# A change to a kernel

A Trainium2 kernel in Tile. Each change is traced through the code before it is run; then its result is given, and at the end why.

## The inputs

From the reference program:

~~~python
D_MODEL = 1024
BATCH = 1
SEQ = 1024
DEPTH = 1
HEAD_DIM = 64
D_MIX = 2 * D_MODEL
A_HEADS = D_MIX // 4 // HEAD_DIM
A_WIDTH = A_HEADS * HEAD_DIM
A_PATTERNS = ((128, 1), (512, 4), (2048, 16))
B_WIDTH = D_MIX // 2
B_HEADS = B_WIDTH // HEAD_DIM
B_GROUPS = 2
B_STATE = 128
B_CONV = 4
B_CHUNK = 128
C_HEADS = D_MIX // 4 // HEAD_DIM
C_KV_HEADS = 2
C_REP = C_HEADS // C_KV_HEADS
C_WIDTH = C_HEADS * HEAD_DIM
C_KV_WIDTH = C_KV_HEADS * HEAD_DIM
C_WINDOW = 128
BAND_BLOCK = 128
NORM_EPS = 1e-6
A_COLS = 4 * A_WIDTH
B_CONV_CH = B_WIDTH + 2 * B_GROUPS * B_STATE
B_COLS = B_WIDTH + B_CONV_CH + B_HEADS
C_COLS = 2 * C_WIDTH + 2 * C_KV_WIDTH
IN_COLS = A_COLS + B_COLS + C_COLS
kernel_name = "hymba_dilated_ssd_sinkswa_trunk"
_drawn_inputs = setup_inputs
def setup_inputs(seed: int = 0) -> dict:
    key = jax.random.key(seed)
    ks = jax.random.split(key, 16)
    f32 = jnp.float32
    x = jax.random.normal(ks[0], (BATCH, SEQ, D_MODEL), f32)
    c = jax.random.normal(ks[1], (BATCH, D_MODEL), f32)
    ada_w = jax.random.normal(ks[2], (DEPTH, D_MODEL, 3 * D_MODEL), f32) * (0.5 * D_MODEL ** -0.5)
    ada_b = jax.random.normal(ks[3], (DEPTH, 3 * D_MODEL), f32) * 0.02
    pre_norm_w = 1.0 + 0.02 * jax.random.normal(ks[4], (DEPTH, D_MODEL), f32)
    post_norm_w = 1.0 + 0.02 * jax.random.normal(ks[5], (DEPTH, D_MODEL), f32)
    w_in = jax.random.normal(ks[6], (DEPTH, D_MODEL, IN_COLS), f32) * D_MODEL ** -0.5
    conv_w = jax.random.normal(ks[7], (DEPTH, B_CONV, B_CONV_CH), f32) * B_CONV ** -0.5
    conv_b = 0.02 * jax.random.normal(ks[8], (DEPTH, B_CONV_CH), f32)
    dt0 = jnp.exp(jax.random.uniform(ks[9], (DEPTH, B_HEADS), f32,
                                     math.log(1e-3), math.log(1e-1)))
    dt_bias = dt0 + jnp.log(-jnp.expm1(-dt0))
    a_log = jnp.log(jax.random.uniform(ks[10], (DEPTH, B_HEADS), f32, 1.0, 16.0))
    d_skip = 1.0 + 0.02 * jax.random.normal(ks[11], (DEPTH, B_HEADS), f32)
    ssm_norm_w = 1.0 + 0.02 * jax.random.normal(ks[12], (DEPTH, B_WIDTH), f32)
    sinks = 0.5 * jax.random.normal(ks[13], (DEPTH, C_HEADS), f32)
    w_out = jax.random.normal(ks[14], (DEPTH, D_MIX, D_MODEL), f32) * D_MIX ** -0.5
    return {"x": x, "c": c, "ada_w": ada_w, "ada_b": ada_b, "pre_norm_w": pre_norm_w,
            "post_norm_w": post_norm_w, "w_in": w_in, "conv_w": conv_w, "conv_b": conv_b,
            "dt_bias": dt_bias, "a_log": a_log, "d_skip": d_skip, "ssm_norm_w": ssm_norm_w,
            "sinks": sinks, "w_out": w_out}
def setup_inputs(seed=0):
    import zlib
    import numpy as np
    out = dict(_drawn_inputs(seed))
    spreads = {}
    factors = {'pre_norm_w': 6.903,
     'post_norm_w': 22.452,
     'conv_b': 64.0,
     'd_skip': 200.0,
     'ssm_norm_w': 200.0,
     'sinks': 200.0}
    for name, (base, spread) in spreads.items():
        noise = np.random.default_rng([zlib.crc32(name.encode()), seed]).standard_normal(out[name].shape)
        drawn = base * np.exp(spread * noise) if base else spread * noise
        out[name] = __import__('jax').numpy.asarray(drawn.astype(out[name].dtype))
    for name, factor in factors.items():
        out[name] = (out[name] * factor).astype(out[name].dtype)
    return out
~~~

## The kernel

This version passes the check below. Parts that the changes do not touch are left out, as marked.

~~~python
import math
from contextlib import ExitStack
import numpy as np
import concourse.bass as bass
import concourse.tile as tile
from concourse import bacc, bass_isa, mybir
from concourse.bass_utils import run_bass_kernel_spmd
from concourse.masks import make_identity
from concourse._compat import with_exitstack
F32 = mybir.dt.float32
F32R = mybir.dt.float32r
AF = mybir.ActivationFunctionType
ALU = mybir.AluOpType
PSUM = bass.MemoryType.PSUM
DRAM = bass.MemoryType.DRAM
P = 128
SEQ = 1024
DM = 1024
NT = SEQ // P
KT = DM // P
IN_COLS = 5904
QA, KA, VA, ZA = 0, 512, 1024, 1536
ZB, XS, BB, CB, DT = 2048, 3072, 4096, 4352, 4608
QC, ZC, KC, VC = 4624, 5136, 5648, 5776
NEG = -1.0e30
EPS = 1e-6
VW = 640
N_RELU = 8
# ... lines 29 to 33 left out
    def band(key, query):
        d = query[None, :] - key[:, None]
        return np.where((d >= 0) & (d <= 128), 0.0, NEG)
# ... lines 37 to 39 left out
    mult = ((d >= 0) & (d <= 128)).astype(np.int64) + ((d >= 0) & (d <= 512) & (d % 4 == 0))
# ... lines 41 to 44 left out
MASK_W = 512 + 1024
def fap(ap, off, dims):
    return bass.AP(tensor=ap.tensor, offset=ap.offset + off, ap=[list(ap.ap[0])] + [list(d) for d in dims])
def f32(ap):
    return ap.bitcast(F32)
@with_exitstack
def trunk_kernel(ctx: ExitStack, tc, x, c, ada_w, ada_b, pre_w, post_w, w_in, conv_w, conv_b,
# ... lines 52 to 54 left out
    const = ctx.enter_context(tc.tile_pool(name="const", bufs=1))
    dram = ctx.enter_context(tc.tile_pool(name="dram", bufs=1, space=DRAM))
    pp = ctx.enter_context(tc.tile_pool(name="pp", bufs=2, space=PSUM))
    pq_cm = tc.tile_pool(name="pq", bufs=2, space=PSUM)
    pq = pq_cm.__enter__()
    pa_cm = tc.tile_pool(name="pa", bufs=2, space=PSUM)
    pa = pa_cm.__enter__()
    def bank(tag="s"):
        if tag in ("pp", "pq"):
            t = (pp if tag == "pp" else pq).tile([P, 512], F32, tag=tag, name="pp")
        else:
            t = pa.tile([P, 512], F32, tag=tag, name="pa_" + tag)
        return t
    ident = const.tile([P, P], F32, name="ident")
    make_identity(nc, ident)
    ones = const.tile([P, P], F32, name="ones")
    dve.memset(ones, 1.0)
    mhalf = const.tile([P, 1], F32, name="mhalf")
    dve.memset(mhalf, -0.5)
    tri = const.tile([P, P], F32, name="tri")
    y_dram = [dram.tile([P, SEQ], F32, name=f"y_dram{i}") for i in range(16)]
    z_dram = [dram.tile([P, SEQ], F32, name=f"z_dram{i}") for i in range(8)]
    v_dram = dram.tile([SEQ, VW], F32, name="v_dram")
    l_dram = [dram.tile([4, SEQ], F32, name=f"l_dram{i}") for i in range(8)]
    m_dram = [dram.tile([2, SEQ], F32, name=f"m_dram{i}") for i in range(4)]
    r_dram = [dram.tile([2, SEQ], F32, name=f"r_dram{i}") for i in range(8)]
    ss_dram = [dram.tile([1, SEQ], F32, name=f"ss_dram{i}") for i in range(2)]
    rs_dram = [dram.tile([1, SEQ], F32, name=f"rs_dram{i}") for i in range(2)]
    at_dram = dram.tile([P, P], F32, name="at_dram")
    hpool_cm = tc.tile_pool(name="hpool", bufs=1)
    hpool = hpool_cm.__enter__()
    h_hi = [hpool.tile([P, SEQ], F32R, name=f"h_hi{i}") for i in range(KT)]
    h_lo = [hpool.tile([P, SEQ], F32R, name=f"h_lo{i}") for i in range(KT)]
    wpool_cm = tc.tile_pool(name="wpool", bufs=2)
    wpool = wpool_cm.__enter__()
    w_in_v = w_in[0].rearrange("(kt p) n -> p kt n", p=P)
    pin = tc.keep_in_program_order
    def load_raw(col0):
        raw = wpool.tile([P, KT, P], F32, tag="w_raw", name="w_raw")
        if isinstance(col0, tuple):
            for i, c0 in enumerate(col0):
                nc.sync.dma_start(raw[:, :, 64 * i:64 * i + 64], w_in_v[:, :, c0:c0 + 64])
        else:
            nc.sync.dma_start(raw, w_in_v[:, :, col0:col0 + P])
        return raw
    def split_w(raw, eng=None):
        hi = wpool.tile([P, KT, P], F32R, tag="w_hi", name="w_hi", bufs=3)
        lo = wpool.tile([P, KT, P], F32R, tag="w_lo", name="w_lo", bufs=3)
        i = act.copy(hi, raw), (eng or dve).tensor_tensor(lo, raw, f32(hi), op=ALU.subtract)
        return hi, lo, i
    def proj_step(ps, hi, lo, kt, halves=(0, 1), pinned=False):
        for i, (w, h) in enumerate(((hi, h_hi), (lo, h_hi), (hi, h_lo))):
            for b in halves:
                ins = pe.matmul(ps[b], w[:, kt, :], h[kt][:, b * 512:(b + 1) * 512],
                                start=(kt == 0 and i == 0), stop=(kt == KT - 1 and i == 2))
                if pinned:
                    pin(ins)
    ready = {}
    def prefetch(col0):
        if col0 is not None:
            ready[col0] = split_w(load_raw(col0))[:2]
    def proj_t(col0):
        if col0 not in ready:
            prefetch(col0)
        hi, lo = ready.pop(col0)
        ps = [bank("pp"), bank("pq")]
        for kt in range(KT):
            proj_step(ps, hi, lo, kt)
        return ps
    def proj_n(pieces, n, evac, slots=None):
        tiles = []
        for k0 in range(0, KT, 3):
            nk = min(3, KT - k0)
            raw = wpool.tile([P, 3, 328], F32, tag="w_raw", name="wn_raw")
# ... lines 129 to 133 left out
            hi = p_hi.tile([P, 3, 328], F32R, tag=t_hi, name="wn_hi", bufs=b_hi)
            act.copy(hi[:, :nk], raw[:, :nk])
            lo = p_lo.tile([P, 3, 328], F32R, tag=t_lo, name="wn_lo", bufs=b_lo)
# ... lines 137 to 148 left out
    def row_bcast(ap, n):
        return bass.AP(tensor=ap.tensor, offset=ap.offset, ap=[[0, P], [1, n]])
    st_cm = tc.tile_pool(name="startup", bufs=1)
    st = st_cm.__enter__()
    row_c = st.tile([8, P], F32, name="row_c")
    rows1 = st.tile([32, P], F32, name="rows1")
# ... lines 155 to 159 left out
    HALF = (slice(0, 512), slice(512, 1024))
    def chunk(name, tag):
        return st.tile([P, DM], F32, tag="rows_" + tag, name=name, bufs=4)
    x_rows, scales, shifts = [], [], []
    def load_x(half):
        for tt in range(4 * half, 4 * half + 4):
            x_rows.append(chunk("x_sb", "ac"[half]))
            nc.sync.dma_start(x_rows[tt], x_v[:, tt, :])
    def load_scale(half):
        scales.append([])
        for k in range(0, KT, 2):
            t = chunk("scale_w", "bd"[half]).rearrange("p (k n) -> p k n", k=2)
            nc.sync.dma_start(t, ada_v[:, k:k + 2, DM + 512 * half:DM + 512 * half + 512])
            scales[half] += [t[:, 0], t[:, 1]]
    first_cols = (BB, CB, XS)
    load_x(0)
    load_scale(0)
    first_raw = [load_raw(first_cols[n]) for n in range(2)] + [st.tile([P, KT, P], F32, name="w_raw3")]
    nc.sync.dma_start(first_raw[2], w_in_v[:, :, first_cols[2]:first_cols[2] + P])
    load_scale(1)
    load_x(1)
    for k in range(KT):
        shifts.append(chunk("shift_w", "ed"[k // 4]))
        nc.sync.dma_start(shifts[k], ada_v[:, k, 0:DM])
    rows2 = st.tile([68, P], F32, name="rows2")
    dsk = const.tile([8, 2], F32, name="dsk")
    dtb = const.tile([P, 16], F32, name="dtb")
    aneg = const.tile([P, 16], F32, name="aneg")
    sink_b = const.tile([P, 8], F32, name="sink_b")
    nc.sync.dma_start(rows2[0:48, :], conv_w[0].rearrange("k (t p) -> (k t) p", p=P))
    nc.sync.dma_start(rows2[48:60, :], conv_b.rearrange("o (t p) -> (o t) p", p=P))
    nc.sync.dma_start(rows2[60:68, :], ssm_w.rearrange("o (t p) -> (o t) p", p=P))
    nc.sync.dma_start(dsk, d_skip.rearrange("o (t h) -> (o t) h", h=2))
    raw3 = load_raw(XS + P)
    nc.sync.dma_start(tri, consts[:, MASK_W:])
# ... lines 195 to 197 left out
    ssq = st.tile([P, NT], F32, name="ssq")
    rstd = st.tile([P, NT], F32, name="rstd")
    def square(tt):
        sq_junk = st.tile([P, DM], F32, tag="sq_junk", name="sq_junk")
        pin(act.activation(sq_junk, x_rows[tt], AF.Square, scale=1.0 / math.sqrt(DM), accum_out=ssq[:, tt:tt + 1]))
        pin(pool.tensor_scalar(rstd[:, tt:tt + 1], ssq[:, tt:tt + 1], EPS, None, op0=ALU.add))
        pin(pool.tensor_tensor(rstd[:, tt:tt + 1], rstd[:, tt:tt + 1], mhalf, op=ALU.pow))
    def normalise(tt):
        pin(dve.tensor_scalar(x_rows[tt], x_rows[tt], rstd[:, tt:tt + 1], None, op0=ALU.mult))
    turned = {}
    def turn(half, j, tag):
        ps = turned[half, j] = bank(tag)
        for i in range(4):
            pin(pe.transpose(ps[:, i * P:(i + 1) * P], x_rows[4 * half + i][:, j * P:(j + 1) * P], ident))
    def scaled_hi(half, j):
        pin(act.activation(h_hi[j][:, HALF[half]], turned[half, j], AF.Identity, scale=sc[:, j:j + 1]))
    def scaled_lo(half, j):
        pin(dve.scalar_tensor_tensor(h_lo[j][:, HALF[half]], turned[half, j], sc[:, j:j + 1],
                                     f32(h_hi[j][:, HALF[half]]), op0=ALU.mult, op1=ALU.subtract))
    h_f = {}
    def exact(half, j):
        if j not in h_f:
            h_f[j] = chunk("h_f", "ba"[j // 4])
        pin(pool.tensor_tensor(h_f[j][:, HALF[half]], f32(h_hi[j][:, HALF[half]]), f32(h_lo[j][:, HALF[half]]),
                               op=ALU.add))
    def shifted_hi(j):
        pin(act.activation(h_hi[j], h_f[j], AF.Identity, bias=sh[:, j:j + 1]))
    def shifted_lo(j):
        pin(dve.scalar_tensor_tensor(h_lo[j], h_f[j], sh[:, j:j + 1], f32(h_hi[j]), op0=ALU.add, op1=ALU.subtract))
    c_one = st.tile([P, KT, 32], F32, name="c_one")
    acc = st.tile([P, 512], F32, name="mod_acc")
    ones2 = const.tile([P, 2], F32, name="ones2")
    sc = st.tile([P, KT], F32, name="sc")
    sh = st.tile([P, KT], F32, name="sh")
    def scale_products(half, ps, ks):
        for k in ks:
            pin(pe.matmul(ps[32 * (k % 4):32 * (k % 4) + 32], c_one[:, k, :], scales[half][k], start=(k < 4),
                          stop=(k >= 4), skip_group_check=True))
    def scale_sums(half):
        ps = bank()
        for i in range(4):
            pin(pe.matmul(ps[:, i:i + 1], acc[:, i * P:(i + 1) * P], ones[:, 0:1], start=(i == 0), stop=True,
                          skip_group_check=True))
        js = slice(4 * half, 4 * half + 4)
        pin(dve.tensor_tensor(sc[:, js], ps[:, 0:4], scale_b1[:, js], op=ALU.add))
        pin(dve.tensor_tensor(sc[:, js], sc[:, js], pre_c[:, js], op=ALU.mult))
    def shift_products(ps, ks):
        for k in ks:
            for part in range(2):
                g = 2 * part + k % 2
                pin(pe.matmul(ps[32 * g:32 * g + 32], c_one[:, k, :], shifts[k][:, HALF[part]], start=(k < 2),
                              stop=(k >= KT - 2), skip_group_check=True))
    def shift_sums():
        ps = bank()
        for i in range(4):
            pin(pe.matmul(fap(ps, i, [[4, 2]]), acc[:, i * P:(i + 1) * P], ones2, start=(i == 0), stop=True,
                          skip_group_check=True))
        pin(dve.tensor_tensor(sh, ps[:, 0:8], shift_b, op=ALU.add))
    cols2 = const.tile([P, 68], F32, name="cols2")
    d_c = const.tile([P, 8], F32, name="d_c")
    ssm_c = const.tile([P, 8], F32, name="ssm_c")
    rows3 = st.tile([8, P], F32, name="rows3")
    def columns2():
        pin(dve.tensor_scalar(rows3.rearrange("t (h p) -> t h p", h=2), fap(dsk, 0, [[1, 2], [0, 64]]), 0.5, None,
                              op0=ALU.mult))
        ps = bank()
        pin(pe.transpose(ps[:, 0:68], rows2, ident[:68, :68]))
        pin(pe.transpose(ps[:, 128:136], rows3, ident[:8, :8]))
        pin(act.copy(cols2, ps[:, 0:68]))
        pin(act.copy(d_c, ps[:, 128:136]))
        pin(dve.tensor_scalar(ssm_c, cols2[:, 60:68], 0.5, None, op0=ALU.mult))
    first_w = [[wpool.tile([P, KT, P], F32R, tag=t, name=t, bufs=3) for t in ("w_hi", "w_lo")] for _ in range(3)]
    def round_w(n, on, ks=slice(0, KT)):
        dst, src = first_w[n][0][:, ks], first_raw[n][:, ks]
        pin(act.copy(dst, src) if on is act else dve.tensor_copy(dst, src))
    def rest_w(n, ks=slice(0, KT)):
        pin(dve.tensor_tensor(first_w[n][1][:, ks], first_raw[n][:, ks], f32(first_w[n][0][:, ks]), op=ALU.subtract))
    def first_steps(half, n, *js):
        for j in js:
            proj_step(first_ps[n], *first_w[n], j, (half,), True)
    sh_w = [st.tile([P, P], F32, name=f"sh_w{n}") for n in range(3)]
    first_sh = const.tile([P, 8], F32, name="first_sh")
    first_shift = [(first_sh[:, n:n + 1], first_sh[:, 4 + n:5 + n]) for n in range(3)]
    def shift_of(n):
        for k in range(KT):
            if k == 0:
                pin(dve.tensor_scalar(sh_w[n], first_raw[n][:, 0], sh[:, 0:1], None, op0=ALU.mult))
            else:
                pin(dve.scalar_tensor_tensor(sh_w[n], first_raw[n][:, k], sh[:, k:k + 1], sh_w[n], op0=ALU.mult,
                                             op1=ALU.add))
    def shift_columns():
        ps = bank()
        for n in range(3):
            pin(pe.matmul(ps[:, n:n + 1], sh_w[n], ones[:, 0:1], start=(n == 0), stop=True, skip_group_check=True))
        pin(dve.tensor_copy(first_sh[:, 0:3], ps[:, 0:3]))
        for n, ct in enumerate((8, 10, 0)):
            pin(dve.scalar_tensor_tensor(first_sh[:, 4 + n:5 + n], first_sh[:, n:n + 1], cols2[:, 36 + ct:37 + ct],
                                         cols2[:, 48 + ct:49 + ct], op0=ALU.mult, op1=ALU.add))
    pin(act.activation(mhalf[:, 0:1], mhalf[:, 0:1], AF.Copy))
    pin(dve.memset(c_one, 0.0))
    pin(dve.memset(ones2, 0.0))
    pin(dve.memset(ones2[0:64, 0:1], 1.0))
    pin(dve.memset(ones2[64:128, 1:2], 1.0))
    warm = bank("pp")
    def constants(n):
        for _ in range(n):
            pin(pe.matmul(warm[:, 0:P], ones, ones, start=True, stop=True))
    constants(4)
    ps_c = bank("o")
    pin(pe.transpose(ps_c[:, :8], row_c, ident[:8, :8]))
    col_c = const.tile([P, 8], F32, name="col_c")
    pin(dve.tensor_copy(col_c, ps_c[:, :8]))
    c_th = st.tile([P, 8], F32, name="c_th")
    pin(act.activation(c_th, col_c, AF.Tanh, scale=0.5))
    c_act = const.tile([P, 8], F32, name="c_act")
    pin(dve.scalar_tensor_tensor(c_act, c_th, 1.0, col_c, op0=ALU.add, op1=ALU.mult))
    pin(dve.tensor_scalar(c_act, c_act, 0.5, None, op0=ALU.mult))
    pin(dve.tensor_copy(c_one[:, :, 0], c_act))
    constants(6)
    ps_r = bank("o")
    pin(pe.transpose(ps_r[:, :32], rows1, ident[:32, :32]))
    cols1 = const.tile([P, 32], F32, name="cols1")
    pin(dve.tensor_copy(cols1, ps_r[:, :32]))
    pre_c, shift_b = cols1[:, 0:8], cols1[:, 8:16]
    scale_b1 = const.tile([P, 8], F32, name="scale_b1")
    pin(dve.tensor_scalar(scale_b1, cols1[:, 16:24], 1.0, None, op0=ALU.add))
    for tt in range(4):
        square(tt)
        normalise(tt)
    constants(22)
    ps = bank()
    scale_products(0, ps, range(4))
    for j in range(4):
        turn(0, j, ("o", "pq")[j % 2])
    scale_products(0, ps, range(4, 8))
    pin(act.copy(acc, ps))
    constants(5)
    scale_sums(0)
    constants(8)
    first_ps = [[bank("pp"), None], [bank("pp"), None], [None, None]]
    ka, kb = slice(0, 4), slice(4, 8)
    round_w(0, dve, ka)
    scaled_hi(0, 0)
    scaled_lo(0, 0)
    scaled_hi(0, 1)
    rest_w(0, ka)
    scaled_lo(0, 1)
    for j in (2, 3):
        scaled_hi(0, j)
        scaled_lo(0, j)
    first_steps(0, 0, 0, 1, 2, 3)
    round_w(1, act)
    rest_w(1)
    round_w(2, act)
    round_w(0, dve, kb)
    rest_w(0, kb)
    rest_w(2)
    for j in range(4):
        exact(0, j)
    turn(0, 4, "pq")
    turn(0, 5, "pq")
    first_steps(0, 1, 0, 1, 2, 3)
    ps = bank()
    scale_products(1, ps, range(4))
    scale_products(1, ps, range(4, 8))
    pin(act.copy(acc, ps))
    first_ps[2][0] = bank("o")
    first_steps(0, 2, 0, 1)
    square(4)
    square(5)
    scale_sums(1)
    normalise(4)
    first_steps(0, 2, 2, 3)
    scaled_hi(0, 4)
    scaled_lo(0, 4)
    scaled_hi(0, 5)
    scaled_lo(0, 5)
    normalise(5)
    square(6)
    for n in range(3):
        first_steps(0, n, 4)
    turn(0, 6, "pq")
    scaled_hi(0, 6)
    scaled_lo(0, 6)
    square(7)
    normalise(6)
    for n in range(3):
        first_steps(0, n, 5)
    turn(0, 7, "pq")
    scaled_hi(0, 7)
    scaled_lo(0, 7)
    normalise(7)
    for n in range(3):
        first_steps(0, n, 6)
    for j in range(2):
        turn(1, j, "s")
        scaled_hi(1, j)
        scaled_lo(1, j)
    for j in range(4, 8):
        exact(0, j)
    for n in range(3):
        first_steps(0, n, 7)
    for n in range(2):
        first_ps[n][1] = bank("pq")
    ps = bank("o")
    shift_products(ps, range(4))
    for j in range(KT):
        if j < KT - 2:
            turn(1, j + 2, "s")
            scaled_hi(1, j + 2)
            scaled_lo(1, j + 2)
        exact(1, j)
        first_steps(1, 0, j)
        first_steps(1, 1, j)
        if j == 0:
            shift_products(ps, range(4, 8))
            pin(act.copy(acc, ps))
        elif j == 2:
            shift_sums()
        elif 3 <= j < 6:
            shift_of(j - 3)
        elif j == 6:
            columns2()
    first_ps[2][1] = bank("o")
    w3 = [wpool.tile([P, KT, P], F32R, tag=t, name=t, bufs=3) for t in ("w_hi", "w_lo")]
    pin(act.copy(w3[0], raw3))
    pin(dve.tensor_tensor(w3[1], raw3, f32(w3[0]), op=ALU.subtract))
    first_w.append(w3)
    for j in range(KT):
        first_steps(1, 2, j)
        if j == 0:
            shift_columns()
        shifted_hi(j)
        shifted_lo(j)
    first_ps.append([bank(), bank()])
    for j in range(KT):
        proj_step(first_ps[3], *w3, j, (0, 1), True)
    st_cm.__exit__(None, None, None)
    bp_cm = tc.tile_pool(name="bpool", bufs=2)
# ... lines 437 to 439 left out
    sink8 = const.tile([P, 8], F32, name="sink8")
    pin(dve.tensor_scalar(sink8, sink_b, 8.0, None, op0=ALU.mult))
    eps_c = const.tile([P, 1], F32, name="eps_c")
    dve.memset(eps_c, EPS)
    def conv_tile(ps, ct, dst, shift=None):
        raw = bp.tile([P, SEQ + 4], F32, tag="conv_raw", name="conv_raw")
        acc = dst
# ... lines 447 to 459 left out
        act.activation(th, acc, AF.Tanh, scale=0.5)
        dve.scalar_tensor_tensor(dst, th, 1.0, acc, op0=ALU.add, op1=ALU.mult)
    def gate_tile(pool_, tag, bufs, col0):
        ps = proj_t(col0)
        g = pool_.tile([P, SEQ], F32, tag=tag, name=tag, bufs=bufs)
        for b in range(2):
            hs = slice(b * 512, (b + 1) * 512)
            act.activation(g[:, hs], ps[b], AF.Tanh, scale=0.5)
            dve.scalar_tensor_tensor(g[:, hs], g[:, hs], 1.0, ps[b], op0=ALU.add, op1=ALU.mult)
        return g
    def conv_group(g, first=()):
        tiles = [("bc", 3, BB + g * P, 8 + g), ("bc", 3, CB + g * P, 10 + g)]
        tiles += [("xs", 5, XS + (4 * g + i) * P, 4 * g + i) for i in range(4)]
        res = []
        for i, (tag, bufs, col0, ct) in enumerate(tiles):
            for nxt in range(max(i, len(first)), min(i + 2, 6)):
                if tiles[nxt][2] not in ready:
                    prefetch(tiles[nxt][2])
            ps = first[i] if i < len(first) else proj_t(col0)
            res.append(bp.tile([P, SEQ], F32, tag=tag, name=tag, bufs=bufs))
            conv_tile(ps, ct, res[-1], first_shift[i] if i < 3 and first else None)
        return res[0], res[1], res[2:]
    prefetch(XS + 2 * P)
    grp0 = conv_group(0, first_ps)
    def small(name):
        t = bp.tile([P, NT, 16], F32, name=name, tag="sm_" + name, bufs=1)
        return t
    dt = small("dt")
    def evac_n1(tt, ps):
        v_st1 = bp.tile([P, 312], F32, tag="v_st1", name="v_st1", bufs=2)
        dve.tensor_copy(dt[:, tt, :], ps[:, 0:16])
        act.copy(v_st1, ps[:, 16:328])
        nc.scalar.dma_start(v_dram[tt * P:(tt + 1) * P, 0:312], v_st1)
    n1_slots = iter([((bp, "ab", 3), (bp, t, n)) for t, n in (("z2", 2), ("z2", 2), ("ssum", 1))])
    for _ in proj_n([(DT, 16), (VC, P), (VA, 184)], 328, evac_n1, n1_slots):
        pass
    def evac_n2(tt, ps):
        v_st2 = bp.tile([P, 328], F32, tag="v_st2", name="v_st2", bufs=2)
        act.copy(v_st2, ps[:, 0:328])
        nc.scalar.dma_start(v_dram[tt * P:(tt + 1) * P, 312:640], v_st2)
    n2 = proj_n([(VA + 184, 328)], 328, evac_n2)
    for _ in range(N2_FIRST):
        next(n2)
    dve.tensor_tensor(dt, dt, fap(dtb, 0, [[0, NT], [1, 16]]), op=ALU.add)
# ... lines 504 to 519 left out
    dve.tensor_tensor(dta, dt, fap(aneg, 0, [[0, NT], [1, 16]]), op=ALU.mult)
# ... lines 521 to 538 left out
    acum_t = bp.tile([P, P], F32, tag="acum_t", name="acum_t", bufs=1)
    act.copy(acum_t, ps_a3[:, 0:P])
    nc.sync.dma_start(at_dram, acum_t)
    def ssd_group(g, bt, ct, xs, fill):
        h0 = 8 * g
        bn = bp.tile([P, NT, P], F32, tag="bn", name="bn", bufs=1)
# ... lines 545 to 549 left out
        h = bp.tile([P, 512], F32, tag="h", name="h", bufs=1)
        for ch in range(NT):
            cs = slice(ch * P, (ch + 1) * P)
            ab = bp.tile([P, 8, P], F32, tag="ab", name="ab", bufs=3)
# ... lines 554 to 556 left out
            if ch:
                e = bp.tile([P, 4, P], F32, tag="e", name="e")
# ... lines 559 to 571 left out
            gm = bp.tile([P, P], F32, tag="gm", name="gm")
# ... lines 573 to 578 left out
            xdt = bp.tile([P, 8, 64], F32, tag="xdt", name="xdt")
            dve.tensor_tensor(xdt, ps_x8, fap(dt, ch * 16 + h0, [[1, 8], [0, 64]]), op=ALU.mult)
            if ch < NT - 1:
                xde = bp.tile([P, 8, 64], F32, tag="xde", name="xde")
# ... lines 583 to 608 left out
    def finish_group(g, xs):
        ssum = bp.tile([P, SEQ], F32, tag="ssum", name="ssum", bufs=1)
# ... lines 611 to 619 left out
        sr = bp.tile([P, SEQ], F32, tag="z2", name="sr", bufs=2)
        pool.partition_all_reduce(sr, ssum, P, bass_isa.ReduceOp.add)
        nc.gpsimd.dma_start(ss_dram[g], sr[0:1])
    def group_norm(g):
        st8 = const.tile([P, 8], F32, name=f"st8_{g}")
        nc.sync.dma_start(st8, ss_dram[g].rearrange("o (p j) -> (o p) j", j=8))
        dve.tensor_scalar(st8, st8, 1.0 / (4 * 512), EPS, op0=ALU.mult, op1=ALU.add)
        pool.tensor_tensor(st8, st8, fap(mhalf, 0, [[0, 8]]), op=ALU.pow)
        nc.sync.dma_start(rs_dram[g].rearrange("o (p j) -> (o p) j", j=8), st8)
    def z_tile(pool_, pr):
        g = gate_tile(pool_, "z2", 2, (ZA + pr * P) if pr < 4 else (ZC + (pr - 4) * P))
        nc.gpsimd.dma_start(z_dram[pr], g)
    def z_tiles(pool_, prs):
        for pr in prs:
            if pr is not None:
                z_tile(pool_, pr)
            yield
    def paced(it, counts):
        for n in counts:
            for _ in range(n):
                next(it, None)
            yield
    def fill_0():
        yield from paced(n2, [2, 2, 2, 2])
        yield from z_tiles(bp, [0, 1])
# ... lines 645 to 653 left out
    pt_cm = tc.tile_pool(name="pt", bufs=2, space=PSUM, reuse_waits="tile")
    pt = pt_cm.__enter__()
    ap_cm = tc.tile_pool(name="apool", bufs=1, reuse_waits="tile")
    ap = ap_cm.__enter__()
    masks = ap.tile([P, MASK_W], F32, tag="masks", name="masks")
    nc.sync.dma_start(masks, consts[:, 0:MASK_W])
    CL = 1024
    def small_bank():
        return pt.tile([P, 512], F32, tag="o", name="pt_o")
    def wide_bank():
        return pt.tile([P, 2, 512], F32, tag="s", name="pt_s")
    def v_near(pr):
        v = ap.tile([P, NT, P], F32, tag="v", name="v_near", bufs=3)
        col = max(pr - 3, 0) * P
        nc.sync.dma_start(v, v_dram.rearrange("(tt p) n -> p tt n", p=P)[:, :, col:col + P])
        return v
    def v_class(pr):
        v = ap.tile([P, NT, P], F32, tag="v", name="v_class", bufs=3)
        src = v_dram.rearrange("(kb p r) n -> p kb r n", p=P, r=4)
        for kb in range(2):
            nc.sync.dma_start(v[:, 4 * kb:4 * kb + 4, :], src[:, kb, :, (pr - 3) * P:(pr - 2) * P])
        return v
    qh, kh, kch, zh = {}, {}, {}, {}
    def split_half(ps, tag, bufs, grouped):
        hi = ap.tile([P, 512], F32R, tag=tag + "_hi", name=tag + "_hi", bufs=bufs)
        lo = ap.tile([P, 512], F32R, tag=tag + "_lo", name=tag + "_lo", bufs=bufs)
        if grouped:
            src = fap(ps, 0, [[P, 4], [1, 4], [4, 32]])
            dst = [fap(d, 0, [[P, 4], [32, 4], [1, 32]]) for d in (hi, lo)]
        else:
            src, dst = ps, (hi, lo)
        act.copy(dst[0], src)
        dve.tensor_tensor(dst[1], src, f32(dst[0]), op=ALU.subtract)
        return hi, lo
    def take_q(pr, b, ps):
        qh[pr, b] = split_half(ps, f"q{b}", 1, pr >= 4)
    def take_k(pr, b, ps):
        pair = split_half(ps, f"k{b}", 2 - b, False)
        for i in range(4 if pr < 4 else 1):
            kh[pr + i, b] = pair
        if pr >= 4:
            kch[pr, b] = []
            for x, name in zip(pair, (f"kc{b}_hi", f"kc{b}_lo")):
                y = ap.tile([P, 512], F32R, tag=name, name=name, bufs=2 - b)
                act.copy(y.rearrange("p (c m) -> p c m", c=4), fap(f32(x), 0, [[1, 4], [4, P]]))
                kch[pr, b].append(y)
    def take_z(pr, b, ps):
        if b == 0:
            zh[pr] = ap.tile([P, 2, 512], F32, tag="z", name="z")
        z = zh[pr][:, b]
        act.activation(z, ps, AF.Tanh, scale=0.5)
        dve.scalar_tensor_tensor(z, z, 1.0, ps, op0=ALU.add, op1=ALU.mult)
        nc.sync.dma_start(z_dram[pr][:, b * 512:(b + 1) * 512], z)
# ... lines 707 to 711 left out
    def prep(tile_):
        weights[tile_] = split_w(raws.pop(tile_, None) or load_raw(cols[tile_]))[:2]
    def half_steps(tile_, b):
        ps = bank("pp")
        hi, lo = weights[tile_]
        for kt in range(KT):
            proj_step({b: ps}, hi, lo, kt, (b,))
            if kt == KT - 1:
                take[tile_[0]](tile_[1], b, ps)
            yield
    duos = [(("q", pr + 1), ("z", pr + 4)) if pr < 3 else (("q", pr + 1), ("k", pr + 1)) for pr in range(7)]
    last_z = ("z", 7)
    def unit_steps(u):
# ... lines 725 to 738 left out
        else:
# ... lines 740 to 747 left out
            yield from half_steps(d[1], 1)
    def near(pr, s, off, kb, qb, n):
        k, q = kh[pr, kb // 4], qh[pr, qb // 4]
        for i, (kk, qq) in enumerate(((0, 0), (0, 1), (1, 0))):
            for r in range(2):
                rows = slice(64 * r, 64 * r + 64)
                pe.matmul(s[:, r, off:off + n * P], k[kk][rows, kb % 4 * P:kb % 4 * P + P],
                          q[qq][rows, qb % 4 * P:(qb % 4 + n) * P], start=(i == 0), stop=(i == 2),
                          skip_group_check=True)
    def classes(pr, b, part, s):
        k, q = kch[pr, b - part], qh[pr, b]
        for c_ in range(4):
            for i, (kk, qq) in enumerate(((0, 0), (0, 1), (1, 0))):
                for r in range(2):
                    rows = slice(64 * r, 64 * r + 64)
                    pe.matmul(fap(s[:, r], 32 * c_, [[P, 4], [1, 32]]), k[kk][rows, P * c_:P * (c_ + 1)],
                              fap(q[qq][rows], 32 * c_, [[P, 4], [1, 32]]), start=(i == 0), stop=(i == 2),
                              skip_group_check=True)
    def scores_near(pr, b):
        s1, s2 = wide_bank(), wide_bank()
        for i in range(2):
            near(pr, s1, 256 * i, 4 * b + i, 4 * b + i, 2)
        near(pr, s2, 0, 4 * b + 2, 4 * b + 2, 2)
        near(pr, s2, 256, 4 * b + 3, 4 * b + 3, 1)
        if b:
            near(pr, s2, 384, 3, 4, 1)
        return s1, s2
    def scores_class(pr, b):
        ss = [wide_bank() for _ in range(1 + b)]
        for part in range(1 + b):
            classes(pr, b, part, ss[part])
        return ss
    class Unit:
        def __init__(self, u):
            self.pr, self.b = divmod(u, 2)
            self.grouped = self.pr >= 4
            self.ls = None
            self.TW = CL + 512 * (1 + self.b)
            self.t = ap.tile([P, 2, self.TW], F32, tag=f"t{self.b}", name="t")
            if self.b == 0:
                pool.memset(self.t[:, :, 0:P], NEG)
        def masked(self, off, s, s_off, n, m_off):
            dims = [[256, n // 256], [1, 256]] if n > 256 and m_off < 512 else [[1, n]]
            rep = [[0, n // 256], [1, 256]] if n > 256 and m_off < 512 else [[1, n]]
            dve.tensor_tensor(fap(self.t, off, [[self.TW, 2], *dims]), fap(s, s_off, [[512, 2], *dims]),
                              fap(masks, m_off, [[0, 2], *rep]), op=ALU.add)
        def mask_near(self, s1, s2):
            nm = 256 if self.grouped else 0
            self.masked(P, s1, 0, 512, nm)
            self.masked(P + 512, s2, 0, 256, nm)
            self.masked(P + 768, s2, 256, P, nm)
            if self.b:
                self.masked(0, s2, 384, P, nm + P)
        def mask_class(self, ss):
            for part, s in enumerate(ss):
                self.masked(CL + 512 * part, s, 0, 512, 512 + 512 * part)
        def maxima(self):
            t, TW, b = self.t, self.TW, self.b
            mx = ap.tile([P, 2, 512], F32, tag="mx", name="mx")
# ... lines 807 to 817 left out
            self.mb = ap.tile([P, 2, 512], F32, tag="mb", name="mb")
            pool.partition_all_reduce(self.mb.rearrange("p h n -> p (h n)"), mx.rearrange("p h n -> p (h n)"), P,
                                      bass_isa.ReduceOp.max)
        def sub_near(self):
            for i in range(2):
                v = fap(self.t, P * i, [[self.TW, 2], [256, 4], [1, P]])
                dve.tensor_tensor(v, v, fap(self.mb, 0, [[512, 2], [P, 4], [1, P]]), op=ALU.subtract)
        def sub_class(self):
            v = fap(self.t, CL, [[self.TW, 2], [512, 1 + self.b], [1, 512]])
            dve.tensor_tensor(v, v, fap(self.mb, 0, [[512, 2], [0, 1 + self.b], [1, 512]]), op=ALU.subtract)
        def exp(self, part):
            v = self.t[:, :, slice(0, CL) if part == "near" else slice(CL, self.TW)]
            act.activation(v, v, AF.Exp, scale=0.125)
        def exp_near(self):
            self.sub_near()
            self.exp("near")
        def exp_class(self):
            self.sub_class()
            self.exp("class")
        def add_near(self):
            t, TW = self.t, self.TW
            self.ls = ap.tile([P, 2, 512], F32, tag="z", name="ls")
            prev, own = (fap(t, P * i, [[TW, 2], [256, 4], [1, P]]) for i in range(2))
            dve.tensor_tensor(fap(self.ls, 0, [[512, 2], [P, 4], [1, P]]), prev, own, op=ALU.add)
        def add_class(self):
            dve.tensor_tensor(self.ls, self.ls, self.t[:, :, CL + 512:CL + 1024], op=ALU.add)
        def values(self, vn, vc):
# ... lines 845 to 852 left out
            for part in range(1 + b if self.grouped else 0):
                for c_ in range(4):
                    mm.append((32 * c_, vc[:, 4 * (b - part) + c_], CL + 512 * part + 32 * c_))
            def at(a, where):
                return a[:, where] if isinstance(where, slice) else fap(a, where, [[P, 4], [1, 32]])
            for i, (dst, v, src) in enumerate(mm):
# ... lines 859 to 874 left out
        def sums_copy(self):
            osb = ap.tile([P, 512], F32, tag="osb", name="osb", bufs=2)
            lsb = ap.tile([P, 512], F32, tag="lsb", name="lsb")
            self.sb = osb, lsb
            for sb, ps in zip(self.sb, self.sums):
                if self.grouped:
                    act.copy(fap(sb, 0, [[P, 4], [4, 32], [1, 4]]), fap(ps, 0, [[P, 4], [1, 32], [32, 4]]))
                else:
                    act.copy(sb, ps)
        def sums_store(self):
            pr, (osb, lsb), hs = self.pr, self.sb, slice(512 * self.b, 512 * self.b + 512)
            if self.grouped:
                nc.scalar.dma_start(y_dram[pr - 4][:, hs], osb)
            else:
                for r in range(2):
                    nc.scalar.dma_start(y_dram[12 + 2 * r + pr // 2][64 * (pr % 2):64 * (pr % 2) + 64, hs],
                                        osb[64 * r:64 * r + 64])
                nc.sync.dma_start(m_dram[pr][:, hs], self.mb[0:1])
            nc.scalar.dma_start(l_dram[pr][:, hs], lsb[0:P:32])
    def rows8(d):
        return d.rearrange("h (p j) -> p h j", j=8)
    def den_load(pr):
        lr = wpool.tile([P, 4, 8], F32, tag="lr", name="lr", bufs=2)
        (nc.gpsimd if pr == 7 else nc.sync).dma_start(lr, rows8(l_dram[pr]))
        mr = None
        if pr < 4:
            mr = wpool.tile([P, 2, 8], F32, tag="mr", name="mr", bufs=2)
            nc.sync.dma_start(mr, rows8(m_dram[pr]))
        return pr, lr, mr
# ... lines 904 to 917 left out
    gpw = const.tile([P, DM], F32, name="gpw")
    def gate_load(k):
        g_t = wpool.tile([P, DM], F32, tag="w_raw", name="g_t")
        if k < KT:
            src = ada_v[:, k, 2 * DM:3 * DM]
        elif k == KT:
            src = bass.AP(tensor=ada_b.tensor, offset=ada_b[0:1, 2 * DM:].offset, ap=[[0, P], [1, DM]])
        else:
            src = row_bcast(post_w, DM)
        nc.sync.dma_start(g_t, src)
        return k, g_t
# ... lines 929 to 942 left out
    raw_wo, wo, rows, acc = {}, {}, {}, {}
    def load_wo(n):
        raw_wo[n] = wpool.tile([P, DM], F32, tag="w_raw", name="wo_raw")
        (nc.sync if n < 4 else nc.gpsimd).dma_start(raw_wo[n], w_out[0][order[n] * P:(order[n] + 1) * P, :])
    def round_wo(n, hi, lo):
        act.copy(hi, raw_wo[n])
        wo[n] = (hi, lo)
    def split_wo(n, hi=None, lo=None):
        if n not in wo:
            round_wo(n, hi, lo)
        hi, lo = wo[n]
        dve.tensor_tensor(lo, raw_wo.pop(n), f32(hi), op=ALU.subtract)
        if n + 2 < 16:
            load_wo(n + 2)
    def branch_rows(g, n, pool_, bufs, yh, yl):
        kt, cs = order[n], slice(256 * g, 256 * g + 256)
        yr = pool_.tile([P, 256], F32, tag="y_raw", name="y_raw", bufs=bufs)
        nc.sync.dma_start(yr, y_dram[kt][:, cs])
        rr = pool_.tile([P, 256], F32, tag="r_raw", name="r_raw", bufs=bufs)
# ... lines 962 to 965 left out
        else:
            pr = kt if kt < 4 else kt - 8
            zr = pool_.tile([P, 256], F32, tag="z_raw", name="z_raw", bufs=bufs)
# ... lines 969 to 977 left out
    def out_products(g, n, i, bs=(0, 1)):
        yh, yl = rows[g, n]
        hi, lo = wo[n]
        for b in bs:
            hs = slice(b * 512, (b + 1) * 512)
            for m, (s_, w_) in enumerate(((yh, hi), (yh, lo), (yl, hi))):
                pe.matmul(acc[2 * g + i][b], s_[:, i * P:(i + 1) * P], w_[:, hs], start=(n == 0 and m == 0),
                          stop=(n == 15 and m == 2))
    def two_banks(kind):
        if kind == "s":
            w = wide_bank()
            return [w[:, 0], w[:, 1]]
        return [bank("pp"), bank("pp")] if kind == "pp" else [small_bank(), small_bank()]
# ... lines 991 to 995 left out
        for _ in half_steps(tile_, 0):
# ... lines 997 to 999 left out
    for u in range(16):
        pr, b = divmod(u, 2)
        steps = unit_steps(u)
        def run(n):
            for _ in range(n):
                next(steps, None)
        if u < 10:
            gates.append(gate_load(u))
        if u == 15:
            for n in range(2):
                load_wo(n)
            first_rows = [ap.tile([P, 512], F32R, tag=f"q0_{x}", name="y_" + x) for x in ("hi", "lo")]
# ... lines 1012 to 1037 left out
        if u == 15:
            for n in range(2):
                round_wo(n, *(wpool.tile([P, DM], F32R, tag="w_" + x, name="wo_" + x, bufs=3) for x in ("hi", "lo")))
# ... lines 1041 to 1064 left out
    acc[0], acc[1] = two_banks("s"), two_banks("s")
    un.exp("near")
    un.exp("class")
    for n in range(2, 4):
        r_ = [ap.tile([P, 512], F32R, tag=f"kc0_{x}", name="y_" + x, bufs=2) for x in ("hi", "lo")] if n == 2 else r_
# ... lines 1070 to 1082 left out
    op_cm = tc.tile_pool(name="opool", bufs=1, reuse_waits="tile")
# ... lines 1084 to 1087 left out
    def load_xr(tt):
        xrs[tt] = op.tile([P, DM], F32, tag="xr", name="xr", bufs=4)
        nc.sync.dma_start(xrs[tt], x_v[:, tt, :])
    def finish_half(tt, b):
        if b == 0:
            xr = xrs.pop(tt)
            ysb = op.tile([P, DM], F32, tag="ysb", name="ysb", bufs=2)
            sq = op.tile([P, 2], F32, tag="sq", name="sq", bufs=2)
            pending.append((tt, xr, ysb, sq))
        xr, ysb, sq = pending[-1][1:]
        ps = acc[tt][b]
        junk = op.tile([P, 512], F32, tag="junk", name="junk")
        act.activation(junk, ps, AF.Square, accum_out=sq[:, b:b + 1])
# ... lines 1101 to 1106 left out
    def finish_rows():
        while pending:
            tt, xr, ysb, sq = pending.pop(0)
            for b, hs in enumerate(halves if tt == NT - 1 else [slice(0, DM)]):
                dve.scalar_tensor_tensor(xr[:, hs], ysb[:, hs], sq[:, 1:2], xr[:, hs], op0=ALU.mult, op1=ALU.add)
                (nc.scalar if b else nc.sync if tt == NT - 1 else nc.gpsimd).dma_start(
                    out[0][tt * P:(tt + 1) * P, hs], xr[:, hs])
    def prepare(g, n):
        branch_rows(g, n, op, 4, *(op.tile([P, 256], F32R, tag="y_" + x, name="y_" + x, bufs=5) for x in ("hi", "lo")))
        if n not in wo:
            if n < 10:
                split_wo(n, h_hi[n - 2], h_lo[n - 2])
            else:
                split_wo(n, *(op.tile([P, DM], F32R, name=f"wo_{x}{n}") for x in ("hi", "lo")))
# ... lines 1121 to 1123 left out
    AHEAD = 3
    kinds = {2: "pp", 3: "o", 4: "s", 5: "s", 6: "pp", 7: "o"}
    prepared = 2
    for at, (g, n) in enumerate(steps):
# ... lines 1128 to 1160 left out
def kernel(x, c, ada_w, ada_b, pre_norm_w, post_norm_w, w_in, conv_w, conv_b, dt_bias, a_log, d_skip,
# ... lines 1162 to 1168 left out
    aps = [nc.dram_tensor(n, a.shape, mybir.dt.from_np(a.dtype), kind="ExternalInput").ap() for n, a in arrays.items()]
    out = nc.dram_tensor("out", arrays["x"].shape, F32, kind="ExternalOutput").ap()
# ... lines 1171 to 1175 left out
~~~

## The check

Each version is built for the chip and then run in the instruction-level simulator with its race detector on. The run must end, and the outputs must be finite and agree with the reference within bounds. A version can fail by a data race, a semaphore race, a deadlock, NaN or inf, wrong values, a read of memory that it has not written, or a refusal by the build. The simulator fills memory that was never written with NaN and refuses most reads of bytes that still belong to an earlier tile. Tile gives a tile its slot at its first write; tiles of one tag take their slots in the order in which the code first writes them, while other ready work may be reordered; a deadlock over slots is found when the kernel is built.

## Change 1, to the kernel above

~~~diff
--- before.py
+++ after.py
@@ -159,7 +159,7 @@
     ada_v = ada_w[0].rearrange("(kt p) n -> p kt n", p=P)
     HALF = (slice(0, 512), slice(512, 1024))
     def chunk(name, tag):
-        return st.tile([P, DM], F32, tag="rows_" + tag, name=name, bufs=4)
+        return st.tile([P, DM], F32, tag="rows_" + tag, name=name, bufs=2 if tag == "e" else 4)
     x_rows, scales, shifts = [], [], []
     def load_x(half):
         for tt in range(4 * half, 4 * half + 4):
@@ -178,8 +178,9 @@
     nc.sync.dma_start(first_raw[2], w_in_v[:, :, first_cols[2]:first_cols[2] + P])
     load_scale(1)
     load_x(1)
+    kept = [st.tile([P, DM], F32, name=f"x_kept{i}") for i in range(2)]
     for k in range(KT):
-        shifts.append(chunk("shift_w", "ed"[k // 4]))
+        shifts.append(chunk("shift_w", "eeddddee"[k]))
         nc.sync.dma_start(shifts[k], ada_v[:, k, 0:DM])
     rows2 = st.tile([68, P], F32, name="rows2")
     dsk = const.tile([8, 2], F32, name="dsk")
@@ -209,6 +210,10 @@
         ps = turned[half, j] = bank(tag)
         for i in range(4):
             pin(pe.transpose(ps[:, i * P:(i + 1) * P], x_rows[4 * half + i][:, j * P:(j + 1) * P], ident))
+    def keep(half, j, on):
+        dst, src = kept[j // 2 - 2][:, HALF[j % 2]], turned[half, j]
+        pin(act.copy(dst, src) if on is act else dve.tensor_copy(dst, src))
+        turned[half, j] = dst
     def scaled_hi(half, j):
         pin(act.activation(h_hi[j][:, HALF[half]], turned[half, j], AF.Identity, scale=sc[:, j:j + 1]))
     def scaled_lo(half, j):
@@ -226,31 +231,31 @@
         pin(dve.scalar_tensor_tensor(h_lo[j], h_f[j], sh[:, j:j + 1], f32(h_hi[j]), op0=ALU.add, op1=ALU.subtract))
     c_one = st.tile([P, KT, 32], F32, name="c_one")
     acc = st.tile([P, 512], F32, name="mod_acc")
-    ones2 = const.tile([P, 2], F32, name="ones2")
     sc = st.tile([P, KT], F32, name="sc")
     sh = st.tile([P, KT], F32, name="sh")
     def scale_products(half, ps, ks):
         for k in ks:
             pin(pe.matmul(ps[32 * (k % 4):32 * (k % 4) + 32], c_one[:, k, :], scales[half][k], start=(k < 4),
                           stop=(k >= 4), skip_group_check=True))
-    def scale_sums(half):
+    def scale_sums(*js):
         ps = bank()
-        for i in range(4):
-            pin(pe.matmul(ps[:, i:i + 1], acc[:, i * P:(i + 1) * P], ones[:, 0:1], start=(i == 0), stop=True,
+        for i, j in enumerate(js):
+            pin(pe.matmul(ps[:, i:i + 1], acc[:, j % 4 * P:(j % 4 + 1) * P], ones[:, 0:1], start=(i == 0), stop=True,
                           skip_group_check=True))
-        js = slice(4 * half, 4 * half + 4)
-        pin(dve.tensor_tensor(sc[:, js], ps[:, 0:4], scale_b1[:, js], op=ALU.add))
-        pin(dve.tensor_tensor(sc[:, js], sc[:, js], pre_c[:, js], op=ALU.mult))
-    def shift_products(ps, ks):
-        for k in ks:
-            for part in range(2):
-                g = 2 * part + k % 2
-                pin(pe.matmul(ps[32 * g:32 * g + 32], c_one[:, k, :], shifts[k][:, HALF[part]], start=(k < 2),
-                              stop=(k >= KT - 2), skip_group_check=True))
+        at = slice(js[0], js[-1] + 1)
+        pin(dve.tensor_tensor(sc[:, at], ps[:, 0:len(js)], scale_b1[:, at], op=ALU.add))
+        pin(dve.tensor_tensor(sc[:, at], sc[:, at], pre_c[:, at], op=ALU.mult))
+    sums = []
+    def shift_part(k):
+        if k == 0:
+            sums.append(st.tile([P, DM], F32, tag="sq_junk", name="shift_sum"))
+            pin(dve.tensor_scalar(sums[0], shifts[0], c_act[:, 0:1], None, op0=ALU.mult))
+        else:
+            pin(dve.scalar_tensor_tensor(sums[0], shifts[k], c_act[:, k:k + 1], sums[0], op0=ALU.mult, op1=ALU.add))
     def shift_sums():
         ps = bank()
-        for i in range(4):
-            pin(pe.matmul(fap(ps, i, [[4, 2]]), acc[:, i * P:(i + 1) * P], ones2, start=(i == 0), stop=True,
+        for j in range(KT):
+            pin(pe.matmul(ps[:, j:j + 1], sums[0][:, j * P:(j + 1) * P], ones[:, 0:1], start=(j == 0), stop=True,
                           skip_group_check=True))
         pin(dve.tensor_tensor(sh, ps[:, 0:8], shift_b, op=ALU.add))
     cols2 = const.tile([P, 68], F32, name="cols2")
@@ -258,8 +263,6 @@
     ssm_c = const.tile([P, 8], F32, name="ssm_c")
     rows3 = st.tile([8, P], F32, name="rows3")
     def columns2():
-        pin(dve.tensor_scalar(rows3.rearrange("t (h p) -> t h p", h=2), fap(dsk, 0, [[1, 2], [0, 64]]), 0.5, None,
-                              op0=ALU.mult))
         ps = bank()
         pin(pe.transpose(ps[:, 0:68], rows2, ident[:68, :68]))
         pin(pe.transpose(ps[:, 128:136], rows3, ident[:8, :8]))
@@ -279,12 +282,9 @@
     first_sh = const.tile([P, 8], F32, name="first_sh")
     first_shift = [(first_sh[:, n:n + 1], first_sh[:, 4 + n:5 + n]) for n in range(3)]
     def shift_of(n):
-        for k in range(KT):
-            if k == 0:
-                pin(dve.tensor_scalar(sh_w[n], first_raw[n][:, 0], sh[:, 0:1], None, op0=ALU.mult))
-            else:
-                pin(dve.scalar_tensor_tensor(sh_w[n], first_raw[n][:, k], sh[:, k:k + 1], sh_w[n], op0=ALU.mult,
-                                             op1=ALU.add))
+        junk = st.tile([P, KT, P], F32, tag="sq_junk", name="sh_junk")
+        pin(dve.tensor_tensor(junk, first_raw[n], fap(sh, 0, [[1, KT], [0, P]]), op=ALU.mult))
+        pin(dve.tensor_reduce(sh_w[n], junk.rearrange("p k n -> p n k"), axis=mybir.AxisListType.X, op=ALU.add))
     def shift_columns():
         ps = bank()
         for n in range(3):
@@ -295,9 +295,6 @@
                                          cols2[:, 48 + ct:49 + ct], op0=ALU.mult, op1=ALU.add))
     pin(act.activation(mhalf[:, 0:1], mhalf[:, 0:1], AF.Copy))
     pin(dve.memset(c_one, 0.0))
-    pin(dve.memset(ones2, 0.0))
-    pin(dve.memset(ones2[0:64, 0:1], 1.0))
-    pin(dve.memset(ones2[64:128, 1:2], 1.0))
     warm = bank("pp")
     def constants(n):
         for _ in range(n):
@@ -327,80 +324,80 @@
     constants(22)
     ps = bank()
     scale_products(0, ps, range(4))
+    for i in range(4):
+        turn(0, 4 + i, ("o", "pq")[i % 2])
+        keep(0, 4 + i, (act, dve)[i % 2])
     for j in range(4):
         turn(0, j, ("o", "pq")[j % 2])
     scale_products(0, ps, range(4, 8))
     pin(act.copy(acc, ps))
+    ka, kb = slice(0, 4), slice(4, 8)
+    round_w(0, dve, ka)
+    rest_w(0, ka)
     constants(5)
     scale_sums(0)
-    constants(8)
-    first_ps = [[bank("pp"), None], [bank("pp"), None], [None, None]]
-    ka, kb = slice(0, 4), slice(4, 8)
-    round_w(0, dve, ka)
     scaled_hi(0, 0)
     scaled_lo(0, 0)
-    scaled_hi(0, 1)
-    rest_w(0, ka)
-    scaled_lo(0, 1)
-    for j in (2, 3):
+    scale_sums(1, 2, 3)
+    constants(2)
+    first_ps = [[bank("pp"), None], [bank("pp"), None], [None, None]]
+    for j in range(1, 4):
         scaled_hi(0, j)
         scaled_lo(0, j)
     first_steps(0, 0, 0, 1, 2, 3)
     round_w(1, act)
     rest_w(1)
     round_w(2, act)
-    round_w(0, dve, kb)
+    rest_w(2)
+    round_w(0, act, kb)
     rest_w(0, kb)
-    rest_w(2)
-    for j in range(4):
-        exact(0, j)
-    turn(0, 4, "pq")
-    turn(0, 5, "pq")
-    first_steps(0, 1, 0, 1, 2, 3)
+    for i, (w, h) in enumerate(((first_w[1][0], h_hi), (first_w[1][0], h_lo), (first_w[1][1], h_hi))):
+        for j in range(4):
+            pin(pe.matmul(first_ps[1][0], w[:, j, :], h[j][:, HALF[0]], start=(i == 0 and j == 0), stop=False))
     ps = bank()
     scale_products(1, ps, range(4))
     scale_products(1, ps, range(4, 8))
+    square(4)
+    square(5)
     pin(act.copy(acc, ps))
     first_ps[2][0] = bank("o")
     first_steps(0, 2, 0, 1)
-    square(4)
-    square(5)
-    scale_sums(1)
+    scale_sums(4, 5, 6, 7)
+    first_steps(0, 2, 2, 3)
+    square(6)
+    scaled_hi(0, 4)
+    scaled_hi(0, 5)
+    square(7)
+    scaled_hi(0, 6)
+    scaled_hi(0, 7)
     normalise(4)
-    first_steps(0, 2, 2, 3)
-    scaled_hi(0, 4)
     scaled_lo(0, 4)
-    scaled_hi(0, 5)
     scaled_lo(0, 5)
     normalise(5)
-    square(6)
-    for n in range(3):
-        first_steps(0, n, 4)
-    turn(0, 6, "pq")
-    scaled_hi(0, 6)
+    normalise(6)
     scaled_lo(0, 6)
-    square(7)
-    normalise(6)
-    for n in range(3):
-        first_steps(0, n, 5)
-    turn(0, 7, "pq")
-    scaled_hi(0, 7)
     scaled_lo(0, 7)
     normalise(7)
-    for n in range(3):
-        first_steps(0, n, 6)
+    for j in range(KT):
+        exact(0, j)
+    for j in range(4, 7):
+        for n in range(3):
+            first_steps(0, n, j)
     for j in range(2):
         turn(1, j, "s")
         scaled_hi(1, j)
+    for k in range(4):
+        shift_part(k)
+    for j in range(2):
         scaled_lo(1, j)
-    for j in range(4, 8):
-        exact(0, j)
     for n in range(3):
         first_steps(0, n, 7)
     for n in range(2):
         first_ps[n][1] = bank("pq")
-    ps = bank("o")
-    shift_products(ps, range(4))
+    shift_part(4)
+    shift_part(5)
+    pin(dve.tensor_scalar(rows3.rearrange("t (h p) -> t h p", h=2), fap(dsk, 0, [[1, 2], [0, 64]]), 0.5, None,
+                          op0=ALU.mult))
     for j in range(KT):
         if j < KT - 2:
             turn(1, j + 2, "s")
@@ -409,12 +406,11 @@
         exact(1, j)
         first_steps(1, 0, j)
         first_steps(1, 1, j)
-        if j == 0:
-            shift_products(ps, range(4, 8))
-            pin(act.copy(acc, ps))
-        elif j == 2:
+        if j < 2:
+            shift_part(6 + j)
+        elif j == 3:
             shift_sums()
-        elif 3 <= j < 6:
+        if 3 <= j < 6:
             shift_of(j - 3)
         elif j == 6:
             columns2()
@@ -422,7 +418,6 @@
     w3 = [wpool.tile([P, KT, P], F32R, tag=t, name=t, bufs=3) for t in ("w_hi", "w_lo")]
     pin(act.copy(w3[0], raw3))
     pin(dve.tensor_tensor(w3[1], raw3, f32(w3[0]), op=ALU.subtract))
-    first_w.append(w3)
     for j in range(KT):
         first_steps(1, 2, j)
         if j == 0:
~~~

### Trace

1. Hunks in order.
 - `chunk`: tag `rows_e` goes from 4 slots to 2.
 - `kept`: two new [P,1024] F32 tiles. Shifts get tags `eeddddee`.
 - `keep`: new PSUM-to-SBUF copy that rebinds `turned[half, j]`.
 - `ones2` is removed. `scale_sums` takes column numbers. `shift_products` becomes `shift_part` on the Vector engine, accumulating in tag `sq_junk`. `shift_sums` runs eight matmuls.
 - The `rows3` write leaves `columns2`.
 - `shift_of` becomes a multiply into `sq_junk` plus `tensor_reduce`.
 - The body order changes: transposes 4 to 7 of half 0 come early, weight rounding moves, and the products of `first_ps[1][0]` are written inline. Squares, normalises and `exact` are regrouped, shift parts inserted.
 - The `"o"` bank for shift products and `first_w.append(w3)` go.

2. Space. `rows_e` loses 2×4096 bytes per partition and `kept` adds 2×4096. `shift_sum` and `sh_junk` are each 4096 bytes, equal to the present `sq_junk`. Only the small `ones2` leaves besides, so the sum does not grow. Do both `kept` tiles get their own slot with `bufs=1`? Their names differ, like `h_hi{i}`, whose eight tiles are live together in a `bufs=1` pool.

3. `keep` indices. j=4 gives `kept[0]` half 0, j=5 `kept[0]` half 1, j=6 `kept[1]` half 0, j=7 `kept[1]` half 1. All four are written by `keep(0, 4 + i, ...)` before `scaled_hi(0, 4)` reads them. The copy's source is the unscaled transpose of `x_rows[0..3]`, normalised before. Scaling later from SBUF gives the same product. The engines are ScalarE and VectorE, both allowed to read PSUM.

4. PSUM tag `o`, two slots, by first write: `ps_c`, `ps_r`, t4, t6, t0, t2, `first_ps[2][0]`, `first_ps[2][1]`. Can t0 wait for ever? It needs t4 released by `keep(0,4,act)`, which needs only the t4 transposes ahead of it on PE. `first_ps[2][0]` needs `scaled_lo(0,0)`, placed earlier on VectorE. `first_ps[2][1]` needs `scaled_lo(0,2)`, also earlier. The removed shift bank no longer stands between.

5. Tag `pq`: t5, t7, t1, t3, then `first_ps[0][1]` and `first_ps[1][1]`. The last two need `scaled_lo(0,1)` and `scaled_lo(0,3)`, issued in `for j in range(1, 4)`. They are first written in the j=0 trip of the loop that holds `first_steps(1, 0, j)`. Tag `pp`: `warm`, `first_ps[0][0]`, `first_ps[1][0]`. The last needs `warm` done, and `constants(2)` precedes both groups on PE.

6. Tag `s`: product bank A, sums(0) B, sums(1,2,3) takes A after `act.copy(acc, ps)`, product(1) takes B, sums(4..7) next, then turn(1,0), turn(1,1). Then turn(1,2) waits `scaled_lo(1,0)`, now behind shift parts 0 to 3 on VectorE. Do those parts depend on PE work after turn(1,2)? Parts 0 to 3 need their loads; loads 2 and 3 need `rows_d`, freed by `scale_products(1, ...)`, earlier on PE. No cycle. At j=3, `shift_sums` takes t(1,4)'s slot, freed at j=2; turn(1,7) at j=5 needs it back after the `sh` add.

7. Shift loads. Slots: shifts 0 and 1 in e, 2 to 5 in d after the scale weights of half 1, 6 in e after part 0, 7 after part 1. All sit on the sync queue, so anything behind load 6 may wait for part 0. Which later sync loads are needed before part 0? `rows2` is read in `columns2` (j=6), `dsk` by the `rows3` write after part 5, `raw3` after the loop, `tri` later still. Nothing before part 0 reads them. `x_rows[4..7]` and `first_raw[2]` are queued ahead of the shifts. Lines 195 to 197 are left out; no printed early reader uses a tile they might load.

8. `raw3` takes `w_raw`, freed by `first_raw[0]` after `shift_of(0)` at j=3. `dsk` is queued before `raw3`, so the `rows3` write does not wait on it. `shift_of(0)` needs `sh`, from parts 0 to 7; loads 6 and 7 are queued before `raw3` too. The chain has an end.

9. `sq_junk`, one slot: squares 0 to 7, then `shift_sum`, then three `sh_junk`. Does `shift_sum` start after square 7 in code? Yes: `square(7)` stands above `shift_part(0)`. Its last readers are the eight matmuls of `shift_sums` at j=3, and `shift_of(0)` follows in the same trip because the second test became `if 3 <= j < 6`. Had it remained `elif`, n=0 would be skipped; it did not.

10. Values of the shift. `col_c[p,k]` is c[128k+p], and `shifts[k]` row p is weight row 128k+p, so the sum holds per-partition partial sums. Matmul j contracts over p with ones, giving `ps[m,j]` for output 128j+m. `sh` had columns i and i+4 from `fap(ps, i, [[4, 2]])`: the same layout. `c_act` is written long before. Start only at j=0 clears the bank's bits and the other columns are then overwritten, as the Trainium skill's PSUM page states for a clear bit; the columns are disjoint and no other group is open in that bank.

11. `scale_sums`. Call (0): acc columns 0..127, `sc[:,0:1]`. Call (1,2,3): acc blocks 1,2,3, `ps[:,0:3]`, `sc[:,1:4]`. Call (4..7): `j % 4` gives blocks 0..3, `sc[:,4:8]`. The second write of `acc` follows the reads of the second call, and Tile orders that. `scaled_hi(0,0)` reads only column 0, already written.

12. `shift_of`. `fap(sh, 0, [[1, KT], [0, P]])` is [P,8,128], matching `first_raw[n]`. The rearranged view is [P,128,8] and the reduce over the last axis gives [P,128] for `sh_w[n]`, the same sum as before. F32 throughout; all operands begin at partition 0, so the two-quadrant case of the VectorE page does not arise. The reduce follows the free dimension, which VectorE supports.

13. First products. For n=1 the inline loop covers hi·h_hi, hi·h_lo and lo·h_hi over j 0..3, twelve terms, start on the first only. Later `first_steps(0, 1, 4..7)` has kt above 0, so no clear; the last has stop. `round_w(1)` and `rest_w(1)` come before. For n=0, ka is rounded before steps 0..3 and kb before step 4. `w_hi` and `w_lo` first writes are in order 0,1,2 and w3 still waits for group 0.

14. `exact(0, j)` for 0..7: tag b was freed by `scale_products(0, ...)`, tag a by the early transposes of x rows 0 to 3. h_f 0..3 then 4..7 keep their order within the tags. Each follows its `scaled_lo(0,j)`; the shifted writes of `h_hi` come after every `exact(1,j)`.

15. ACT and VectorE mutual waits. ACT: square 4, square 5, acc copy, square 6, hi 4, hi 5, square 7, hi 6, hi 7. VectorE: sc, normalise 4, lo 4, lo 5, normalise 5, normalise 6, lo 6, lo 7, normalise 7. ACT waits VectorE only for `sc`, at the front of that list. No loop.

16. Removed names. `ones2` and `first_w[3]` have no printed reader; `w3` is passed directly. Left-out lines cannot be read for them.

17. Weighing. No fault was found. The riskiest access is load 6 of the shifts in a two-slot tag on a shared queue, closed by `shift_part(0)` coming before every use of what is queued behind. Next is the shared single `sq_junk` slot, closed by `shift_sums()` standing before `shift_of(j - 3)`. The forecast is a pass.

Verdict before the run: it passes the check (chance of passing: 87 in 100).

### Result

The version passed the check. It also gave the right result on a Trainium2 chip.

## Why change 1 passed

A near version deadlocked:

~~~text
DeadlockException: Deadlock detected!
Tile pa_o_350 (needed by I-351, InstMatmult from kernel.py::212) is waiting for a slot of tag 'o' of pool 'pa' (bufs=2); all of that tag's slots are held by pa_o_326, pa_o_338.
Tile shift_w_203 (needed by I-204, InstDMACopy from kernel.py::184) is waiting for a slot of tag 'rows_d' of pool 'startup' (bufs=4); all of that tag's slots are held by scale_w_181, scale_w_183, scale_w_185, scale_w_187.
Tile x_kept_197 (needed by I-331, InstTensorCopy from kernel.py::215) is waiting for a slot of tag 'rows_e' of pool 'startup' (bufs=4); all of that tag's slots are held by shift_w_199, shift_w_201, shift_w_211, shift_w_213.
[cut]
~~~

From that version to this one:

~~~diff
--- before.py
+++ after.py
@@ -160,5 +160,5 @@
     HALF = (slice(0, 512), slice(512, 1024))
     def chunk(name, tag):
-        return st.tile([P, DM], F32, tag="rows_" + tag, name=name, bufs=4)
+        return st.tile([P, DM], F32, tag="rows_" + tag, name=name, bufs=2 if tag == "e" else 4)
     x_rows, scales, shifts = [], [], []
     def load_x(half):
@@ -179,5 +179,5 @@
     load_scale(1)
     load_x(1)
-    kept = [chunk("x_kept", "e") for _ in range(2)]
+    kept = [st.tile([P, DM], F32, name=f"x_kept{i}") for i in range(2)]
     for k in range(KT):
         shifts.append(chunk("shift_w", "eeddddee"[k]))
@@ -246,13 +246,15 @@
         pin(dve.tensor_tensor(sc[:, at], ps[:, 0:len(js)], scale_b1[:, at], op=ALU.add))
         pin(dve.tensor_tensor(sc[:, at], sc[:, at], pre_c[:, at], op=ALU.mult))
+    sums = []
     def shift_part(k):
         if k == 0:
-            pin(dve.tensor_scalar(shifts[0], shifts[0], c_act[:, 0:1], None, op0=ALU.mult))
+            sums.append(st.tile([P, DM], F32, tag="sq_junk", name="shift_sum"))
+            pin(dve.tensor_scalar(sums[0], shifts[0], c_act[:, 0:1], None, op0=ALU.mult))
         else:
-            pin(dve.scalar_tensor_tensor(shifts[0], shifts[k], c_act[:, k:k + 1], shifts[0], op0=ALU.mult, op1=ALU.add))
+            pin(dve.scalar_tensor_tensor(sums[0], shifts[k], c_act[:, k:k + 1], sums[0], op0=ALU.mult, op1=ALU.add))
     def shift_sums():
         ps = bank()
         for j in range(KT):
-            pin(pe.matmul(ps[:, j:j + 1], shifts[0][:, j * P:(j + 1) * P], ones[:, 0:1], start=(j == 0), stop=True,
+            pin(pe.matmul(ps[:, j:j + 1], sums[0][:, j * P:(j + 1) * P], ones[:, 0:1], start=(j == 0), stop=True,
                           skip_group_check=True))
         pin(dve.tensor_tensor(sh, ps[:, 0:8], shift_b, op=ALU.add))
@@ -377,6 +379,4 @@
     scaled_lo(0, 7)
     normalise(7)
-    pin(dve.tensor_scalar(rows3.rearrange("t (h p) -> t h p", h=2), fap(dsk, 0, [[1, 2], [0, 64]]), 0.5, None,
-                          op0=ALU.mult))
     for j in range(KT):
         exact(0, j)
@@ -397,4 +397,6 @@
     shift_part(4)
     shift_part(5)
+    pin(dve.tensor_scalar(rows3.rearrange("t (h p) -> t h p", h=2), fap(dsk, 0, [[1, 2], [0, 64]]), 0.5, None,
+                          op0=ALU.mult))
     for j in range(KT):
         if j < KT - 2:
~~~

The riskiest place is where the kept copies live. In the near version, `kept = [chunk("x_kept", "e") for _ in range(2)]` put them in `rows_e`. The loads of shifts 0, 1, 6 and 7 come first in the code and took all four slots. The message says this: `x_kept_197` waits, slots held by four `shift_w` tiles. Likely the rest follows: the keep copies cannot run, so the turned banks in tag `o` stay held (`pa_o_326`, `pa_o_338`), PE stops before `scale_products(1, ...)`, and the `scale_w` tiles keep `rows_d`. The shift parts that would free `rows_e` stand later still. The rule is the stated one: a slot comes at first write, in code order within a tag.

Here `name=f"x_kept{i}"` gives each kept tile its own slot, and `rows_e` drops to two. Shift loads 6 and 7 then wait for shifts 0 and 1 to be released; the load of `dsk` stands after them in the code. The sum in `sums[0]` lets part 0 release shift 0; shift 1 is last read by part 1 with either accumulator. The `rows3` write, which reads `dsk`, now stands after `shift_part(5)`. That move is not shown to be needed: in the message `shift_w_211` and `shift_w_213` already hold slots while the earlier load of `shift_w_203`, on the same queue, still waits, so Tile lets a ready, unpinned load pass a waiting one. With `shifts[0]` still the accumulator and two slots, load 7 would wait for part 6 (not run).

The trace in hindsight. The forecast was right. Step 2 decided it with the separate names of `kept`; steps 7 and 8 closed the two-slot shift queue and the `dsk` read. Step 4 is false in "which needs only the t4 transposes": the keep copy also needs a slot for its kept tile, exactly what the near version lacked, and its turn behind earlier pinned ACT work. Step 2 had already supplied that slot, so the conclusion stands. Step 7 is too strict in "so anything behind load 6 may wait for part 0": the message shows later shift loads placed ahead of a waiting one on the same queue; its conclusion stands too. The pass settles the slot cycles of steps 4 to 9 for this build. Steps 7 and 16 left lines open: loads in the omitted part after `tri`, and unseen readers of `ones2`; the pass shows that neither hurts.

To carry over. When a new tile joins a tag whose other tiles are loaded earlier in the code, count slots in first-write order and check that a release comes before the new tile's first write; when a tag shrinks, check that each load that now waits has its release placed before the first instruction that needs its data.
